# A change to a kernel

A Trainium2 kernel in Tile. Each change is traced through the code before it is run; then its result is given, and at the end why.

## The inputs

From the reference program:

~~~python
D_MODEL = 2048
BATCH = 1
SEQ = 256
DEPTH = 2
N_MIXERS = 2
N_LAYERS_A = (DEPTH + N_MIXERS - 1) // N_MIXERS
N_LAYERS_B = DEPTH // N_MIXERS
CHUNK = 64
EPS = 1e-6
A_HEADS = 8
A_DV = D_MODEL // A_HEADS
A_DK = A_DV // 2
A_QK = A_HEADS * A_DK
A_V = A_HEADS * A_DV
A_IN = 2 * A_QK + 2 * A_V + 4 * A_HEADS
B_EXPAND = 128
B_HEADS = D_MODEL // B_EXPAND
B_DK = B_EXPAND
B_DV = D_MODEL // B_HEADS
B_F = B_HEADS * B_DK
B_V = B_HEADS * B_DV
B_IN = 3 * B_F + 2 * B_V
D_FF = 5504
CONV_W = 3
kernel_name = "hybrid_mlstm_hgrn2_convglu_encoder"
_drawn_inputs = setup_inputs
def setup_inputs(seed: int = 0) -> dict:
    key = jax.random.key(seed)
    ks = jax.random.split(key, 20)
    f32 = jnp.float32
    nrm = lambda k, shape, scale: jax.random.normal(k, shape, f32) * scale
    i_bias = -3.0 + 0.1 * jax.random.normal(ks[0], (N_LAYERS_A, 2, A_HEADS), f32)
    f_bias = jnp.linspace(3.0, 6.0, A_HEADS, dtype=f32) + 0.1 * jax.random.normal(ks[1], (N_LAYERS_A, 2, A_HEADS), f32)
    b_gate = jnp.stack([i_bias[:, 0], f_bias[:, 0], i_bias[:, 1], f_bias[:, 1]], axis=1).reshape(N_LAYERS_A, 4 * A_HEADS)
    return {
        "x": jax.random.normal(ks[2], (BATCH, SEQ, D_MODEL), f32),
        "norm_mix_g": 1.0 + nrm(ks[3], (DEPTH, D_MODEL), 0.02),
        "norm_ffn_g": 1.0 + nrm(ks[4], (DEPTH, D_MODEL), 0.02),
        "mlstm_w_in": nrm(ks[5], (N_LAYERS_A, D_MODEL, A_IN), D_MODEL ** -0.5),
        "mlstm_b_gate": b_gate,
        "mlstm_head_g": 1.0 + nrm(ks[6], (N_LAYERS_A, A_V), 0.02),
        "mlstm_w_out": nrm(ks[7], (N_LAYERS_A, A_V, D_MODEL), A_V ** -0.5),
        "hgrn_w_in": nrm(ks[8], (N_LAYERS_B, D_MODEL, B_IN), D_MODEL ** -0.5),
        "hgrn_lb": nrm(ks[9], (DEPTH, B_F), 0.5),
        "hgrn_head_g": 1.0 + nrm(ks[10], (N_LAYERS_B, B_V), 0.02),
        "hgrn_w_out": nrm(ks[11], (N_LAYERS_B, B_V, D_MODEL), B_V ** -0.5),
        "ffn_w_up": nrm(ks[12], (DEPTH, D_MODEL, 2 * D_FF), D_MODEL ** -0.5),
        "ffn_conv_w": nrm(ks[13], (DEPTH, CONV_W, D_FF), CONV_W ** -0.5),
        "ffn_conv_b": nrm(ks[14], (DEPTH, D_FF), 0.02),
        "ffn_w_down": nrm(ks[15], (DEPTH, D_FF, D_MODEL), D_FF ** -0.5),
        "final_g": 1.0 + nrm(ks[16], (D_MODEL,), 0.02),
    }
def setup_inputs(seed=0):
    import zlib
    import numpy as np
    out = dict(_drawn_inputs(seed))
    spreads = {}
    factors = {'mlstm_head_g': 3.77,
     'hgrn_head_g': 21.318,
     'ffn_conv_b': 3.556,
     'final_g': 8.444,
     'norm_ffn_g': 3.522}
    for name, (base, spread) in spreads.items():
        noise = np.random.default_rng([zlib.crc32(name.encode()), seed]).standard_normal(out[name].shape)
        drawn = base * np.exp(spread * noise) if base else spread * noise
        out[name] = __import__('jax').numpy.asarray(drawn.astype(out[name].dtype))
    for name, factor in factors.items():
        out[name] = (out[name] * factor).astype(out[name].dtype)
    return out
~~~

## The kernel

This version passes the check below. Parts that the changes do not touch are left out, as marked.

~~~python
from contextlib import ExitStack
import numpy as np
import concourse.bass as bass
import concourse.tile as tile
from concourse import mybir
F32 = mybir.dt.float32
F32R = mybir.dt.float32r
I32 = mybir.dt.int32
AF = mybir.ActivationFunctionType
ALU = mybir.AluOpType
PSUM = bass.MemoryType.PSUM
P = 128
T = 256
D = 2048
KT = D // P
FT = 5504 // P
FA = 22
FB = FT - FA
AH = 8
BH = 16
EPS = 1e-6
QSCALE = 128 ** -0.5
BIG = 1.0e4
NEG = -3.0e38
_COLS = [
    ("mix_g", 2 * KT), ("ffn_g", 2 * KT), ("a_head_g", KT), ("b_head_g", KT),
    ("lb", 2 * KT), ("b_gate", 1), ("conv_b", 2 * FT), ("conv_w", 2 * 3 * FT),
]
OFF, _n = {}, 0
for _name, _w in _COLS:
    OFF[_name] = _n
    _n += _w
NPP = _n
STEP = 1.9
SPREAD = 2.4
LOOK = 3
RAW = 3
WB = 4
MORE = 2
MIX = 5
# ... lines 41 to 49 stand in the diff
QUAD = 32
TMS = (0, 4, 8, 11, 15, 18, 21)
LEVELS = (1, 2, 4, 8, 16, 32, 64)
FINE = 5
C_ID, C_MF, C_MB, C_SUM, C_LV = 0, 128, 384, 640, 768
MASKS = C_LV - C_MF
NCST = C_LV + FINE * QUAD
def trunk_kernel(ctx, tc, xT, x_d, fg_d, pp_d, cst_d, w_gate, w_first, w_aq, w_ak, w_av, w_ao, w_aout, w_ao2,
                 w_bq, w_bv, w_bg, w_bout, w_bo2, w_up, w_d0, w_d1, w_d3, out, mscr, tscr):
    nc = tc.nc
    act, dve, pool, pe = nc.scalar, nc.vector, nc.gpsimd, nc.tensor
    keep = ctx.enter_context(tc.tile_pool(name="keep", bufs=1))
    wpool = ctx.enter_context(tc.tile_pool(name="wpool", bufs=1))
    ev = ctx.enter_context(tc.tile_pool(name="ev", bufs=1))
    psm = ctx.enter_context(tc.tile_pool(name="psm", bufs=4, space=PSUM))
    psa = ctx.enter_context(tc.tile_pool(name="psa", bufs=4, space=PSUM))
    pp = keep.tile([P, NPP], F32, name="pp")
    ident = keep.tile([P, P + 32], F32, name="ident")[:, 0:P]
    ones = keep.tile([P, P], F32, name="ones")
    pad = keep.tile([P, 8], F32, name="pad")
    hmx = keep.tile([P, 2], F32, name="mhalf")
    hm = keep.tile([P, 2, D], F32, name="hm")
    def col(name, i):
        o = OFF[name] + i
        return pp[:, o:o + 1]
    def aux(name):
        return psa.tile([P, 512], F32, tag="aux", name=name)
    class Side:
        def __init__(self):
            self.now, self.jobs = 0.0, []
        def push(self, gen):
            self.jobs.append([gen, self.now])
# ... lines 82 to 86 left out
        def tick(self, dt):
            self.now += dt
            for job in list(self.jobs):
                if job[1] <= self.now:
                    self.step(job)
        def until(self, ready):
            while not ready():
                assert self.jobs
                for job in list(self.jobs):
# ... lines 96 to 98 left out
    side, held = Side(), []
    class Chunk:
        def __init__(self, kind, src, nk, x, done, before=None, last=False, swap=(), first=False, paced=False, fixed=False):
            self.last, self.swap, self.first, self.paced, self.fixed = last, swap, first, paced, fixed
            self.kind, self.src, self.nk, self.x, self.done, self.before = kind, src, nk, x, done, before
            self.width = {"fm": 256, "tm": 512, "st": 512}[kind]
    pin = tc.keep_in_program_order
    turns = dict(w=0, t=0)
    def load_raw(src, b0, b1, start=nc.sync.dma_start):
        raw = wpool.tile([P, 2048], F32, tag="raw", bufs=RAW, name="raw")
        start(raw[:, :b1 - b0], src[:, b0:b1])
        return raw
    def split_weights(chunks):
        def parts(r, m, pin=lambda ins: ins, more=None):
# ... lines 113 to 117 left out
            wh, wl = (where.tile([P, 1024], F32R, tag=n, bufs=bufs, name=n) for n in ("wh", "wl"))
            pin(act.copy(wh[:, :m], r))
            pin(dve.tensor_tensor(wl[:, :m], r, wh[:, :m].bitcast(F32), ALU.subtract))
            return wh, wl
        first, loaded = chunks[0], []
        raws = first.load(loaded, chunks[1])
        for k in range(KT):
            for i in range(k, k + 2 if k else 1) if k % 2 == 0 else ():
                first.x(i, pin)
            wh, wl = parts(raws[k], 512, pin)
            if k == 1:
                first.x(1, pin)
            yield wh, wl, 1
        for ch in chunks[1:]:
# ... lines 132 to 135 left out
            for b0 in range(0, total, 2048):
                b1 = min(total, b0 + 2048)
                raw = loaded.pop(0) if loaded else load_raw(ch.src, b0, b1, late if ch.paced else nc.sync.dma_start)
                for c0 in range(0, b1 - b0, 1024):
                    m = min(1024, b1 - b0 - c0)
                    at = b0 + c0 if ch is chunks[1] else total
                    if at == 0:
                        first.gate()
                    if at < LOOK * 1024:
                        wh, wl = parts(raw[:, c0:c0 + m], m, pin)
                    elif ch is chunks[2] and b0 == c0 == 0:
                        wh, wl = parts(raw[:, c0:c0 + m], m, first.behind_v)
                    else:
                        wh, wl = parts(raw[:, c0:c0 + m], m)
# ... lines 150 to 155 left out
    def split_squares(ch, parts):
        units, raws, kept = (ch.nk + 1) // 2, {}, {}
        side.until(lambda: all(ch.waits))
        def raw(u):
            if u not in raws and u < units:
                n = 1536 if u in ch.stored else min(2048, 1024 * ch.nk - 2048 * u)
                raws[u] = load_raw(ch.src, 2048 * u, 2048 * u + n)
# ... lines 163 to 167 left out
        def combine(u):
            r, T = raw(u), temporary(ch.pool, "T")
            B11, B22, B21, B12 = (r[:, j * 512:(j + 1) * 512] for j in range(4))
            T2, T3, T4 = (T[:, j * 512:(j + 1) * 512] for j in range(3))
            for x, y, out in ((B12, B22, T3), (B12, B11, B12), (B22, B12, T2), (B21, T2, T4)):
                dve.tensor_tensor(out, x, y, ALU.subtract)
            kept[u] = T
        for u in range(units):
            r = raw(u)
            yield *parts(r[:, 0:1024], 1024, more=ch.pool), 1
            if u + 1 in ch.seven and u + 1 not in ch.stored:
                combine(u + 1)
            if u in ch.seven:
# ... lines 181 to 183 left out
            if u in ch.seven:
                yield *parts(kept[u][:, 1024:1536], 512, more=ch.pool), 1
    def banks():
        return [psm.tile([P, 512], F32, tag="mm", name="mm") for _ in range(2)]
    def squares_by_seven(ch, fetch, ready):
        P1, P6, P7, P5 = psm_ = banks() + banks()
        C11, C12, C21, C22 = psa_ = [aux("pc") for _ in range(4)]
        begun = set()
        held.append(ch)
        def product(ps, x, w, stop, pin=lambda ins: ins, bank=None):
            (xh, xl), (wh, wl) = x, w
            bank = bank or id(ps)
            for i, (a, b) in enumerate(((xh, wh), (xh, wl), (xl, wh))):
                pin(pe.matmul(ps, a, b, start=bank not in begun, stop=stop and i == 2))
# ... lines 198 to 202 left out
        def ending(u0):
            while len(ready) < ch.nk - 2 * u0:
                fetch()
            for t in range(2):
                c, todo, left = (C11, C12, C21, C22)[2 * t:2 * t + 2], [], iter(ready)
                for k in range(2 * u0, ch.nk, 2):
                    p, x0 = next(left)[:2], half(ch.x(k), t)
                    todo += [(0, x0, block(p, 0))]
                    if k + 1 == ch.nk:
                        todo += [(1, x0, block(p, 1))]
                        break
                    q, x1 = next(left)[:2], half(ch.x(k + 1), t)
                    todo += [(1, x1, block(p, 1)), (0, x1, block(q, 0)), (1, x0, block(q, 1))]
                if t:
                    todo.sort(key=lambda o: o[0])
                end = [max(i for i, o in enumerate(todo) if o[0] == j) for j in range(2)]
                tail = [o for o in todo if o[0]] if t else []
                for i, (j, x, w) in enumerate(todo[:len(todo) - len(tail)]):
                    product(c[j], x, w, i == end[j], pin)
                if t:
                    rest, n = psm.tile([P, 512], F32, tag="mm", name="rest"), len(tail) - 1
                    for i, (_, x, w) in enumerate(tail):
                        product(c[1][:, 0:256], x, [v[:, 0:256] for v in w], i == n, pin, id(c[1]))
                    for i, (_, x, w) in enumerate(tail):
                        product(rest[:, 0:256], x, [v[:, 256:512] for v in w], i == n, pin, id(rest))
                    c = (*c, rest)
                ch.half(c, t)
        units, last = (ch.nk + 1) // 2, max(ch.seven)
        alone = max(set(range(units)) - set(ch.seven))
        for u in range(units):
            if ch.last and u == units - END:
                ending(u)
                held.pop()
                return
            fetch()
            p = ready.pop(0)
            end = u == units - 1
            if 2 * u + 1 == ch.nk:
                x = ch.x(2 * u)
                for ps, t, w in ((C11, 0, 0), (C12, 0, 1), (C21, 1, 0), (C22, 1, 1)):
                    product(ps, half(x, t), block(p[:2], w), True)
                side.tick(2.7)
                break
            x0, x1 = ch.x(2 * u), ch.x(2 * u + 1)
            A11, A21, A12, A22 = half(x0, 0), half(x0, 1), half(x1, 0), half(x1, 1)
            def products(*them):
                for ps, x, w in them:
                    product(ps, x, w, u == last if ps in psm_ else end)
                    side.tick(0.65)
            def piece():
                fetch()
                q = ready.pop(0)[:2]
                return block(q, 0), block(q, 1)
            B11, B22 = block(p[:2], 0), block(p[:2], 1)
            if u in ch.seven:
                S1, S3, S2, S4 = ch.sums(u)
                products((P1, A11, B11))
                if not end:
                    products((C12, S4, B22))
# ... lines 262 to 281 stand in the diff
        held.pop()
        ch.done(psa_)
    def stream(chunks):
        pieces = split_weights(chunks)
        ready = []
        def fetch():
            p = next(pieces, None)
            if p is not None:
                ready.append(p)
        for _ in range(LOOK):
            fetch()
        for ch in chunks:
            if ch.before:
                ch.before()
            if ch.kind == "st":
                squares_by_seven(ch, fetch, ready)
                continue
            ps = banks()
            k = 0
            while k < ch.nk:
                fetch()
                wh, wl, n = ready.pop(0)
                if ch.kind == "fm":
                    ops = [(kk, f, part) for kk in range(n) for f in range(2) for part in "hl"]
                    for i in ch.swap:
                        i -= 2 * k
                        if 0 <= i < 2 * n - 1:
                            ops[2 * i + 1:2 * i + 3] = ops[2 * i + 2], ops[2 * i + 1]
                    hold = pin if ch.fixed else lambda ins: ins
                    for kk, f, part in ops:
                        x = ch.x(k + kk)
                        c = kk * ch.width + f * P
                        if part == "h":
                            hold(pe.matmul(ps[f], wh[:, c:c + P], x, start=k + kk == 0, stop=False))
                            continue
                        if f:
                            side.tick(0.65)
                        hold(pe.matmul(ps[f][:, 0:T], wl[:, c:c + P], x[:, 0:T], start=False, stop=k + kk == ch.nk - 1))
                    k += n
                    continue
                for kk in range(n):
                    x = ch.x(k)
                    st, sp = k == 0, k == ch.nk - 1
                    c = slice(kk * 512, (kk + 1) * 512)
                    ops = [(t, i) for t in range(2) for i in range(3)]
                    if ch.first and k in (0, 2):
                        ops.sort(key=lambda o: (0, 2, 1)[o[1]])
                    for t, i in ops:
                        a, w = ((0, wh), (0, wl), (T, wh))[i]
                        pe.matmul(ps[t], x[:, a + t * P:a + (t + 1) * P], w[:, c], start=st and i == 0, stop=sp and i == 2)
                    side.tick(1.3)
                    k += 1
            ch.done(ps)
    def split(dst, src, gcol, pin=lambda ins: ins):
        pin(act.activation(dst[:, 0:T], src, AF.Copy, scale=gcol))
        pin(dve.scalar_tensor_tensor(dst[:, T:2 * T], src, gcol, dst[:, 0:T].bitcast(F32), ALU.mult, ALU.subtract))
    def fm_sum(mp, ps, dst):
        b = mp.tile([P, T], F32, tag="b", bufs=3, name="b")
        act.copy(b, ps[:, T:2 * T])
        dve.tensor_tensor(dst, ps[:, 0:T], b, ALU.add)
    def fm_scaled(mp, ps, R, dst, scale=None):
        fm_sum(mp, ps, dst)
        if scale is None:
            dve.tensor_tensor(dst, dst, R, ALU.mult)
        else:
# ... lines 347 to 352 stand in the diff
            self.xs, self.rc_, self.R_ = [None] * KT, None, None
        def take(self, k, src, g=None, *pin):
            self.xs[k] = keep.tile([P, 2 * T], F32R, tag=f"xt{k}", name=f"xt{k}")
            split(self.xs[k], src, col(self.g, self.o + k) if g is None else g, *pin)
        def squares(self, c, pin=lambda ins: ins):
            if c == 0:
                self.ss = ev.tile([P, 2, 4], F32, tag="ss8", bufs=2, name="ss8")
            cs = slice(512 * c, 512 * c + 512)
            for t in range(2):
                square(hm[:, t, cs], self.ss[:, t, c:c + 1], pin)
        def total(self, pin=lambda ins: ins):
            ss = self.ss
            pin(dve.tensor_tensor(ss[:, :, 0:2], ss[:, :, 0:2], ss[:, :, 2:4], ALU.add))
            pin(dve.tensor_tensor(ss[:, :, 0:1], ss[:, :, 0:1], ss[:, :, 1:2], ALU.add))
        def add(self, c):
            self.squares(c)
            side.push(self.turn(c))
        def turn(self, c):
            yield 2.5
            while held and not held[-1].rest:
                yield 1.0
            for k0 in (4 * c, 4 * c + 2):
                pz = psm.tile([P, 512], F32, tag="mm", name="pz") if held else aux("pz")
                for k in (k0, k0 + 1):
                    for t in range(2):
                        o = (k - k0) * T + t * P
                        pe.transpose(pz[:, o:o + P], hm[:, t, k * P:(k + 1) * P], ident)
                for k in (k0, k0 + 1):
                    self.take(k, pz[:, (k - k0) * T:(k - k0 + 1) * T])
                yield 1.0
            if c == 3:
                self.total()
                self.finish()
                self.spread()
        def finish(self):
            sums = [self.ss[:, t, 0:1] for t in range(2)]
            rc = ev.tile([P, 2], F32, tag="rc", bufs=2, name="rc")
            for t in range(2):
                dve.tensor_scalar(rc[:, t:t + 1], sums[t], 1.0 / D, EPS, ALU.mult, ALU.add)
# ... lines 392 to 398 stand in the diff
            for t in range(2):
                pe.matmul(pr[:, t * P:(t + 1) * P], ones[:, 0:P], dg[:, t * P:(t + 1) * P], start=True, stop=True)
            self.R_ = ev.tile([P, T], F32, tag="R", bufs=1, name="R")
            act.copy(self.R_, pr[:, 0:T])
        @property
        def R(self):
            side.until(lambda: self.R_ is not None)
            return self.R_
        @property
        def rc(self):
            side.until(lambda: self.rc_ is not None)
            return self.rc_
        def x(self, k):
            side.until(lambda: self.xs[k] is not None)
            return self.xs[k]
    class FinalNorm:
        def begin(self, mp):
            small = mp.tile([P, 64], F32, name="fss")
            self.ss = small[:, 0:8].rearrange("p (a b) -> p a b", a=2)
            self.rc = small[:, 8:10]
        def load(self):
            self.g = [keep.tile([P, 512], F32, tag=f"xt{c}", name=f"fg{c}") for c in range(4)]
            for c in range(4):
                pool.dma_start(self.g[c], fg_d[:, c * 512:(c + 1) * 512].broadcast_to([P, 512]))
        def add(self, c):
            cs = slice(512 * c, 512 * c + 512)
            for t in range(2):
                square(hm[:, t, cs], self.ss[:, t, c:c + 1])
            side.push(self.scale(c))
        def scale(self, c):
# ... lines 429 to 465 left out
    def square(src, total, pin=lambda ins: ins):
        jk = ev.tile([P, 512], F32, tag="jk", bufs=1, name="jk")
        pin(act.activation(jk, src, AF.Square, accum_out=total))
    def head_scale(ss, width):
        rs = ev.tile([P, 2], F32, tag="rs", bufs=6, name="rs")
# ... lines 471 to 473 left out
    def project(wsrc, nk, x, norm):
        def done(c):
            def f_(ps):
# ... lines 477 to 479 left out
                if norm is not None:
                    norm.add(c)
            return f_
        return [Chunk("tm", wsrc(c), nk, x, done(c)) for c in range(4)]
    def slot(j, name, more=None):
        where = keep if j < KT else more
        return where.tile([P, 2 * T], F32R, tag=f"yt{j}", name=f"{name}{j}")
    def token_sums(mp, i, a, b, S, last=None):
        m = 384 if last else 512
        sx = mp.tile([P, 2 * m], F32R, tag=f"sx{i}", name="sx")
        for i, (x, y, op) in enumerate(((a[:, P:T], b[:, P:T], ALU.add), (a[:, P:T], a[:, 0:P], ALU.subtract),
                                        (S[:, 0:P], a[:, 0:P], ALU.subtract), (b[:, 0:P], S[:, 2 * P:3 * P], ALU.subtract))):
            dve.tensor_tensor(S[:, i * P:(i + 1) * P], x, y, op)
        act.copy(sx[:, 0:m], S[:, 0:m])
        dve.tensor_tensor(sx[:, m:2 * m], S[:, 0:m], sx[:, 0:m].bitcast(F32), ALU.subtract)
        if last:
            act.copy(last[0], S[:, m:512])
            dve.tensor_tensor(last[1], S[:, m:512], last[0].bitcast(F32), ALU.subtract)
        return [(sx[:, i * P:(i + 1) * P], sx[:, m + i * P:m + (i + 1) * P]) for i in range(m // P)] + ([last] if last else [])
    def pair(src, nk, c0, x, sums, norm, seven):
        def part(t, c):
            o = 512 * (c0 + c)
            return hm[:, t, o:o + 512]
        def mid(ps):
            P1, P6, P7, P5 = ps
            u = ev.tile([P, 512], F32, tag="jk", bufs=1, name="u")
            act.copy(u, P1)
            dve.tensor_tensor(part(0, 0), part(0, 0), P1, ALU.add)
            dve.tensor_tensor(u, u, P6, ALU.add)
            dve.tensor_tensor(part(0, 1), part(0, 1), P5, ALU.add)
            dve.tensor_tensor(part(0, 1), part(0, 1), u, ALU.add)
            dve.tensor_tensor(part(1, 1), part(1, 1), P5, ALU.add)
            dve.tensor_tensor(u, u, P7, ALU.add)
            pool.tensor_tensor(part(1, 0), part(1, 0), u, ALU.add)
            pool.tensor_tensor(part(1, 1), part(1, 1), u, ALU.add)
        def done(ps):
            for c in range(2):
                for t in range(2):
                    h = part(t, c)
                    dve.tensor_tensor(h, h, ps[2 * t + c], ALU.add)
                if norm is not None and c == 0:
                    norm.add(c0)
            if norm is not None:
                side.push(second())
        def second():
            yield 3.0
            norm.add(c0 + 1)
        ch = Chunk("st", src, nk, x, done)
        ch.mid, ch.seven, ch.sums = mid, seven, sums
        ch.stored, ch.waits, ch.pool, ch.ends, ch.rest = {}, (), None, False, False
        return ch
    def prepare(tiles, todo, first, period, finished, start, ahead):
        loaded = []
        def load(i):
            if i < len(todo):
                r = tiles(i)
                for j in range(2):
# ... lines 537 to 542 stand in the diff
            load(1)
        for i, (_, dst) in enumerate(todo):
# ... lines 545 to 551 stand in the diff
            if ahead:
                load(i + 2)
            yield period / 3
            if not ahead:
                load(i + 1)
        finished.append(True)
    early = ([], []), ([], [])
    def prepare_early(mp, layer, first, period):
        todo, finished = early[layer]
        side.push(prepare(lambda i: [mp.tile([P, 1024], F32, tag=f"p{j}", name="praw") for j in range(2)],
                          todo, first, period, finished, late, False))
    def store(ch, src, u, todo):
        ch.stored[u] = tscr[turns["t"]]
        turns["t"] += 1
        todo.append((src[:, 2048 * u:2048 * (u + 1)], ch.stored[u]))
    def mixed(w, w2, x, norm, close, layer=None):
        c0, _, _, c3 = project(lambda c: w[c // 3], KT, x, norm)
        op, SX, first = ExitStack(), {}, c0.done
        def sums(u):
            side.until(lambda: u in SX)
            return SX[u]
        two = pair(w2, KT, 1, x, sums, norm, SEVEN_MIX)
        if layer is not None:
            for u in SEVEN_MIX:
                store(two, w2, u, early[layer][0])
            two.waits = [early[layer][1]]
        def token():
            for i, u in enumerate(SEVEN_MIX):
                f = temporary(two.pool, "f")
                for j in range(2):
                    y = x(2 * u + j).bitcast(F32)
                    dve.tensor_tensor(f[:, j * T:(j + 1) * T], y[:, 0:T], y[:, T:2 * T], ALU.add)
                SX[u] = token_sums(two.pool, i, f[:, 0:T], f[:, T:2 * T], f[:, 2 * T:4 * T])
                yield 5.0
        def done(ps):
            side.drain()
            close()
            two.pool = op.enter_context(tc.tile_pool(name="op", bufs=1))
            two.pool.tile([P, LEAD], F32, name="lead")
            first(ps)
            side.push(token())
        c0.done, c3.before = done, op.close
        return [c0, two, c3]
    def mlstm(norm, nxt):
# ... lines 596 to 605 left out
        box = {}
        def load(loaded, follower):
            raws = [keep.tile([P, 512], F32, tag=f"yt{k}", name=f"raw{k}") for k in range(KT)]
            def w(k):
                pin(nc.sync.dma_start(raws[k], w_first[:, k * 512:(k + 1) * 512]))
# ... lines 611 to 616 left out
            for k in range(2, KT, 2):
                pin(nc.sync.dma_start(gx[:, KT + k * T:KT + (k + 2) * T], xT[:, KT + k * T:KT + (k + 2) * T]))
# ... lines 619 to 621 left out
            for b in (0, 2048):
                r = wpool.tile([P, 2048], F32, tag="raw", bufs=RAW, name="raw")
                loaded.append(r)
                for c in (0, 1024):
                    late(r[:, c:c + 1024], follower.src[:, b + c:b + c + 1024])
# ... lines 627 to 633 left out
        def first_x(k, pin=None):
            if pin is not None:
                norm.take(k, hx[:, k], gx[:, k:k + 1], pin)
            return norm.xs[k]
        def begin():
# ... lines 639 to 641 left out
            mp = box["mp"] = stack.enter_context(tc.tile_pool(name="ml", bufs=1))
# ... lines 643 to 646 left out
        def gates(gs):
            with tc.tile_pool(name="gt", bufs=1) as gp:
                R = norm.R
                gz = gp.tile([P, T], F32, name="gz")
                pg = aux("pg")
                pe.matmul(pg[:, 0:T], SUM, gs, start=True, stop=True)
# ... lines 653 to 664 left out
                dve.scalar_tensor_tensor(e, u, 1.0, e, ALU.subtract, ALU.subtract)
                dve.reciprocal(u, u)
                dve.tensor_tensor(e, e, u, ALU.mult)
                dve.tensor_tensor(lf, xf, l, ALU.subtract)
# ... lines 669 to 674 left out
                scan(B[f_, 126::-1], ones[f_, 0:127], lf[f_, 127:0:-1], 0.0, ALU.mult, ALU.subtract)
                scan(B[b_, 127::-1], ones[b_, 0:128], lf[b_, 127::-1], 0.0, ALU.mult, ALU.add)
                scan(B[b_, 129:256], ones[b_, 0:127], lf[b_, 128:255], 0.0, ALU.mult, ALU.subtract)
# ... lines 678 to 680 left out
                dve.tensor_tensor(C[:, 1:T + 1], gz[0:H], B, ALU.subtract)
                dve.tensor_tensor(C[f_, 0:1], lf[f_, 0:1], B[f_, 0:1], ALU.subtract)
                dve.tensor_tensor(C[b_, T + 1:T + 2], lf[b_, T - 1:T], B[b_, T - 1:T], ALU.subtract)
# ... lines 684 to 687 left out
                def turn():
# ... lines 689 to 692 left out
                    act.copy(box["cc"], pt[:, 0:P].rearrange("p (a b) -> p a b", a=2))
# ... lines 694 to 701 left out
        def two_parts(ps, name, scale=None):
            z = box["mp"].tile([P, T], F32, tag="qk", bufs=2, name="qk")
            zs = box["mp"].tile([P, 2 * T], F32R, tag=name, bufs=2, name=name)
            fm_scaled(box["mp"], ps, norm.R, z, scale)
            act.copy(zs[:, 0:T], z)
            dve.tensor_tensor(zs[:, T:2 * T], z, zs[:, 0:T].bitcast(F32), ALU.subtract)
            return zs
        def weights(hd):
# ... lines 710 to 714 left out
            W = mp.tile([P, 768], F32, tag="W", bufs=2, name="W")
            for lo, hi, s, dr, t0, mk in segs:
                cs = cc[:, s, dr * 32 + hd:dr * 32 + hd + 1]
                dve.scalar_tensor_tensor(W[:, lo:hi], Mb[:, dr, t0:t0 + hi - lo], cs, mk, ALU.subtract, ALU.max)
            act.activation(W, W, AF.Exp, scale=-1.0)
            return W
        def head(st, j):
            mp, emn = box["mp"], box["emn"]
            hd = 2 * st["pr"] + j
            q, k, V, W = st["q"][j], st["k"][j], st["V"], st["W"][j]
# ... lines 725 to 728 left out
            for lo, hi, s, dr, t0, mk in segs:
                dve.tensor_tensor(W[:, lo:hi], W[:, lo:hi], S[:, s * T + t0:s * T + t0 + hi - lo], ALU.mult)
            Wh = mp.tile([P, 768], F32R, tag="Wh", bufs=2, name="Wh")
            Wl = mp.tile([P, 768], F32R, tag="Wl", bufs=2, name="Wl")
            act.copy(Wh, W)
            dve.tensor_tensor(Wl, W, Wh.bitcast(F32), ALU.subtract)
# ... lines 735 to 752 left out
            for t in range(2):
                jk = ev.tile([P, 512], F32, tag="jk", bufs=1, name="jk")
                act.activation(jk[:, 0:T], y[:, t], AF.Square, accum_out=ss[:, t:t + 1])
# ... lines 756 to 774 left out
        chunks = []
        for pr in range(AH // 2):
            st = dict(pr=pr, y=[None, None], W=[None, None])
            def done_v(ps, pin=lambda ins: ins, st=st):
                Vh, Vl = box["V"]
                for t in range(2):
                    v, sc = ps[t].rearrange("p (a b) -> p a b", a=2), norm.rc[:, t:t + 1]
                    pin(act.activation(Vh[:, t, :, 0:256], v, AF.Copy, scale=sc))
                    pin(dve.scalar_tensor_tensor(Vl[:, t, :, 0:256], v, sc, Vh[:, t, :, 0:256].bitcast(F32),
                                                 ALU.mult, ALU.subtract))
                st["V"] = (Vh, Vl)
            def done_q(ps, st=st):
                st["q"] = [two_parts(ps[j], "q", QSCALE) for j in range(2)]
                for j in range(2):
                    st["W"][j] = weights(2 * st["pr"] + j)
            def done_k(ps, st=st):
                st["k"] = [two_parts(ps[j], "k") for j in range(2)]
                for j in range(2):
                    side.push(head(st, j))
            def done_o(ps, st=st):
                sg = box["mp"].tile([P, 2, 512], F32, tag="sg", bufs=1, name="sg")
                for t in range(2):
                    act.activation(sg[:, t], ps[t], AF.Sigmoid, scale=norm.rc[:, t:t + 1])
                st["sg"] = sg
                side.push(finish(st))
            def gate():
                pin(dve.tensor_tensor(gw, gw, gx[:, 0:KT].unsqueeze(2).broadcast_to([P, KT, GATES]), ALU.mult))
            def sums():
                for c in range(4):
                    norm.squares(c, pin)
                norm.total(pin)
            def done_first(ps, done_v=done_v):
                pq = aux("pq")
# ... lines 808 to 817 stand in the diff
                prepare_early(box["mp"], 0, 62.0, 25.0)
            last = {}
            def note(ins):
                last[ins.ins.engine] = ins.ins.name
                return pin(ins)
            def behind_v(ins):
                tc.add_manual_dep(ins.ins, last[ins.ins.engine],
                                  mybir.DependencyInfo(mybir.DependencyClass.NoSync, mybir.DependencyReason.DATA),
                                  reason="order")
                return ins
            def start(gs):
                yield 6.0
                norm.spread()
                yield 1.0
                gates(gs)
            if pr == 0:
                chunks.append(Chunk("tm", w_first, KT, first_x, done_first, first=True))
                chunks[0].load, chunks[0].gate, chunks[0].sums, chunks[0].behind_v = load, gate, sums, behind_v
            else:
                chunks.append(Chunk("tm", w_av[pr - 1], KT, norm.x, done_v, paced=True))
            chunks.append(Chunk("fm", w_aq[pr], KT, norm.x, done_q, swap=((), (2,), (1,), (2,))[pr], paced=pr > 0))
            chunks.append(Chunk("fm", w_ak[pr], KT, norm.x, done_k, paced=pr > 0))
            chunks.append(Chunk("tm", w_ao[pr], KT, norm.x, done_o, paced=pr > 0))
        def yx(k):
            side.until(lambda: YT[k] is not None)
            return YT[k]
        return chunks + mixed(w_aout, w_ao2, yx, nxt, stack.close)
    def hgrn(norm, nxt):
        YT = [None] * KT
        stack = ExitStack()
        box = {}
        def begin():
            mp = box["mp"] = stack.enter_context(tc.tile_pool(name="hg", bufs=1))
# ... lines 851 to 860 left out
            for i in range(2):
                dve.tensor_tensor(t0[:, i], raw[:, i], t1, ALU.subtract)
# ... lines 863 to 868 left out
            dve.tensor_tensor(lb, lb, t0[:, 0], ALU.subtract)
            dve.tensor_scalar(oml, lb, -1.0, 1.0, ALU.mult, ALU.add)
        def blocks(z, h):
            return bass.AP(z.tensor, z.offset, [list(z.ap[0]), [640, 2], [2 * h, T // (2 * h)], [T + h, 2], [1, h]])
        def gview(g, n, h):
            return bass.AP(g.tensor, g.offset + 1, [list(g.ap[0]), [n, 2], [2, n // 2], [n - 1, 2], [0, h]])
        def take(hd, what, ps):
            mp = box["mp"]
            st = heads[hd]
            if what == 0:
                st["q"] = mp.tile([P, T], F32, tag="q", bufs=2, name="q")
                fm_scaled(mp, ps, norm.R, st["q"], box["oml"][:, hd:hd + 1])
# ... lines 881 to 885 left out
            KZ, QZ, G = st["QK"][:, 0:512], st["QK"][:, 640:1152], st["G"]
            z = mp.tile([P, T], F32, tag="z", bufs=2, name="z")
            fm_scaled(mp, ps, norm.R, z)
# ... lines 889 to 900 left out
        def head(hd):
# ... lines 902 to 905 left out
            QK = st["QK"]
# ... lines 907 to 910 left out
            def gather(h):
# ... lines 912 to 917 left out
                act.copy(m, blocks(QK, h))
# ... lines 919 to 924 left out
            def both(ps):
# ... lines 926 to 931 left out
            for li, h in enumerate(LEVELS):
                two, by = blocks(QK, h), gview(G, n, h)
                for j in range(2):
                    dve.tensor_tensor(two[:, j], two[:, j], by[:, j], ALU.mult)
                if h < 64:
                    ms.append(gather(2 * h))
# ... lines 938 to 940 left out
                    G = G2
# ... lines 942 to 952 left out
            for j in range(4):
                o = slice(j * QUAD, (j + 1) * QUAD)
                act.copy(AD[o], both(pa[o, 0:T])[:, :, o])
            for i in range(FINE):
                dve.copy_predicated(AD, mask[i], both(pd[:, i * 64:(i + 1) * 64]))
            act.copy(AT, pa.rearrange("p (a b) -> p a b", a=4))
            for j in range(4):
                o = slice(j * QUAD, (j + 1) * QUAD)
                act.copy(AT[o, 0:2, o], AD[o])
# ... lines 962 to 972 left out
            act.copy(y, py[:, 0:T])
            for t in range(2):
                jk = ev.tile([P, 512], F32, tag="jk", bufs=1, name="jk")
                act.activation(jk[:, 0:P], y[:, t * P:(t + 1) * P], AF.Square, accum_out=ss[:, t:t + 1])
# ... lines 977 to 994 left out
        heads = [dict() for _ in range(BH)]
        chunks, vs, gs, fs = [], [], [], []
        for qd in range(BH // 4):
            four = dict()
            def done_v(ps, four=four):
                four["V"] = box["mp"].tile([P, 2, 512], F32, tag="V", bufs=1, name="V")
                for t in range(2):
                    act.activation(four["V"][:, t], ps[t], AF.Copy, scale=norm.rc[:, t:t + 1])
            def done_g(ps, four=four, qd=qd):
                sg = four["sg"] = box["mp"].tile([P, 2, 512], F32, tag="sg", bufs=1, name="sg")
                for t in range(2):
                    act.activation(sg[:, t], ps[t], AF.Sigmoid, scale=norm.rc[:, t:t + 1])
                    dve.scalar_tensor_tensor(sg[:, t], ps[t], norm.rc[:, t:t + 1], sg[:, t], ALU.mult, ALU.mult)
                side.push(finish(qd, four))
            vs.append(Chunk("tm", w_bv[qd], KT, norm.x, done_v, begin if qd == 0 else None, paced=True))
            gs.append(Chunk("tm", w_bg[qd], KT, norm.x, done_g, paced=True))
            for i in range(6):
# ... lines 1012 to 1016 left out
                fs.append(Chunk("fm", w_bq[n], KT, norm.x, done_i, swap=(2, 13) if n in TMS else (4, 15), paced=True))
            for j in range(4):
                heads[4 * qd + j]["qd"] = four
        for n, ch in enumerate(fs):
            if n in TMS:
                i = TMS.index(n)
                chunks.append((vs, gs)[i % 2][i // 2])
            chunks.append(ch)
        chunks.append(gs[3])
# ... lines 1026 to 1028 left out
        return chunks + mixed(w_bout, w_bo2, yx, nxt, stack.close, 1)
    def ffn(layer, norm, nxt):
        stack = ExitStack()
        ending = isinstance(nxt, FinalNorm)
        box = {}
        chunks, pairs, lists = [], [], []
        def begin():
            box["mp"] = stack.enter_context(tc.tile_pool(name="ff", bufs=1))
            box["mp"].tile([P, LEAD], F32, name="lead")
            for ch in pairs:
                ch.pool = box["mp"]
            if ending:
                nxt.begin(box["mp"])
        def done_up(f, i, GT, SX, seven, other):
            def go(ps):
                mp, R = box["mp"], norm.R
                avc = temporary(mp, "avc")
                a, v, c = (avc[:, j * T:(j + 1) * T] for j in range(3))
                for z, p in ((a, ps[0]), (v, ps[1])):
                    act.copy(z, p[:, T:2 * T])
                    dve.tensor_tensor(z, p[:, 0:T], z, ALU.add)
                av = avc[:, 0:2 * T].rearrange("p (a b) -> p a b", a=2)
                dve.tensor_tensor(av, av, R.unsqueeze(1).broadcast_to([P, 2, T]), ALU.mult)
                cw = [col("conv_w", (layer * 3 + w) * FT + f) for w in range(3)]
                act.activation(c, a, AF.Identity, bias=col("conv_b", layer * FT + f), scale=cw[1])
                dve.scalar_tensor_tensor(c[:, 1:T], a[:, 0:T - 1], cw[0], c[:, 1:T], ALU.mult, ALU.add)
                dve.scalar_tensor_tensor(c[:, 0:T - 1], a[:, 1:T], cw[2], c[:, 0:T - 1], ALU.mult, ALU.add)
                act.activation(c, c, AF.Gelu)
                dve.tensor_tensor(c, c, v, ALU.mult)
                g = slot(i, "g", mp)
# ... lines 1059 to 1073 stand in the diff
        for part, (f0, nf) in enumerate(((0, FA), (FA, FB))):
            GT, SX, todo, finished, sevens = [], {}, [], [], SEVEN[2 * layer + part]
            lists.append((todo, finished))
            def prep(todo=todo, finished=finished, nf=nf):
                if not pairs[0].pool:
# ... lines 1079 to 1093 stand in the diff
                    if n:
                        ch.waits.append(finished)
                    left = left[n:]
                assert not left
# ... lines 1098 to 1107 stand in the diff
                    chunks[-2].before, chunks[-1].half = nxt.load, nxt.half
                else:
                    chunks[-1].ends = True
        return chunks, stack.close
    pool.memset(ones, 1.0)
    pool.memset(hmx, -0.5)
    pool.memset(pad, 0.0)
    pool.memset(pad[:, 0:4:2], 1.0)
    idle = aux("idle")
    for i in range(90):
        o = i % 4 * QUAD
        pe.matmul(idle[o:o + QUAD, 0:53], ones[:, 0:QUAD], ones[:, 0:53], start=True, stop=True)
    n0, n1, n2, n3 = Norm("mix_g", 0), Norm("ffn_g", 0), Norm("mix_g", KT), Norm("ffn_g", KT)
    nf = FinalNorm()
    chunks = mlstm(n0, n1)
    c, close0 = ffn(0, n1, n2)
    chunks += c
    c = hgrn(n2, n3)
    b = c[0].before
    def swap():
        close0()
        b()
    c[0].before = swap
    chunks += c
    c, close1 = ffn(1, n3, nf)
    chunks += c
    stream(chunks)
    close1()
def _cols(w, width):
    K, N = w.shape
# ... lines 1138 to 1151 left out
        same = (s // (2 * h) == t // (2 * h)) & (s // h != t // h)
        c[:, C_LV + i * QUAD:C_LV + (i + 1) * QUAD] = same[:QUAD, :QUAD][np.arange(P) % QUAD]
    return c
def layout(x, norm_mix_g, norm_ffn_g, mlstm_w_in, mlstm_b_gate, mlstm_head_g, mlstm_w_out, hgrn_w_in, hgrn_lb,
# ... lines 1156 to 1177 left out
    return dict(
# ... lines 1179 to 1181 left out
        pp=np.ascontiguousarray(np.concatenate([parts[n] for n, _ in _COLS], axis=1)),
# ... lines 1183 to 1194 left out
def build(nc, ins, out_shape=(2, P, D), **kw):
    ap = {k: nc.dram_tensor("in_" + k, a.shape, mybir.dt.from_np(a.dtype), kind="ExternalInput").ap()
          for k, a in ins.items()}
    out = nc.dram_tensor("out", out_shape, F32, kind="ExternalOutput").ap()
    mscr = nc.dram_tensor("mscr", (64, T), F32, kind="Internal").ap()
    tscr = nc.dram_tensor("tscr", (len(SEVEN_MIX) + sum(len(s) for pairs in SEVEN for s in pairs), P, 2048), F32, kind="Internal").ap()
# ... lines 1201 to 1206 left out
def kernel(**inputs):
    import concourse.bacc as bacc
    from concourse.bass_utils import run_bass_kernel_spmd
    ins = layout(**inputs)
    nc = bacc.Bacc("TRN2", target_bir_lowering=False, num_devices=1, dynamic_dma_scratch_size=SCRATCH)
    build(nc, ins)
    r = run_bass_kernel_spmd(nc, [{"in_" + k: a for k, a in ins.items()}], core_ids=[0])
    got = r.results[0]["out"]
    return np.ascontiguousarray(got).reshape(1, T, D)
~~~

## The check

Each version is built for the chip and then run in the instruction-level simulator with its race detector on. The run must end, and the outputs must be finite and agree with the reference within bounds. A version can fail by a data race, a semaphore race, a deadlock, NaN or inf, wrong values, a read of memory that it has not written, or a refusal by the build. The simulator fills memory that was never written with NaN and refuses most reads of bytes that still belong to an earlier tile. Tile gives a tile its slot at its first write; tiles of one tag take their slots in the order in which the code first writes them, while other ready work may be reordered; a deadlock over slots is found when the kernel is built. The race detector takes semaphore waits and drains, with what follows from them, as order. Queue order serves between TensorE's matmuls and transposes, except in the row-tile case below; on another engine it does not order a compute instruction's write after an earlier compute instruction's read, whatever the distance. It also counts as data races, when nothing orders them, two engines on one PSUM bank and 32-partition quadrant, reads included; two matmuls from different row tiles of one tiling mode into one bank and quadrant; and two Pool instructions in which different Q7 cores both read or both write the same 16 partitions, the cores being counted from each operand's start partition. A wait on an engine's compute instruction covers its earlier compute instructions. Most reads of SBUF or PSUM bytes last written under another tensor's name are refused, padding included.

## Change 1, to the kernel above

~~~diff
--- before.py
+++ after.py
@@ -41,9 +41,10 @@
 LEAD = 48
 TEMP = 3
 GATES = 4 * AH
-SEVEN = (range(1, 11), range(1, 11)), (range(1, 10), range(1, 9)), (range(1, 11), range(1, 11)), (range(1, 10), range(1, 8))
+SEVEN = (range(1, 10), range(1, 11)), (range(1, 9), range(1, 9)), (range(1, 10), range(1, 11)), (range(1, 9), range(1, 8))
+FLY = (2,), (5,), (2,), ()
 FIRST = 6
-SPLIT = 2, 1
+SPLIT = (0, 2, 5), (0, 2, 5)
 END = 3
 SCRATCH = 4096
 SEVEN_MIX = (2, 4, 6)
@@ -262,20 +263,21 @@
                 T2, T3 = piece()
                 products((P6, S2, T2), (P7, S3, T3))
                 B21, T1 = piece()
+                if not end:
+                    products((C11, A12, B21))
                 products((P5, S1, T1))
+                T4, _ = piece()
+                if not end:
+                    products((C21, A22, T4))
                 if u == last:
                     ch.mid(psm_)
                     ch.rest = ch.ends
                 if end:
-                    products((C12, S4, B22))
-                products((C11, A12, B21))
-                T4, _ = piece()
-                products((C21, A22, T4))
+                    products((C12, S4, B22), (C11, A12, B21), (C21, A22, T4))
                 continue
             B21, B12 = piece()
-            both = [(C11, (A11, B11), (A12, B21)), (C12, (A11, B12), (A12, B22)),
-                    (C21, (A21, B11), (A22, B21)), (C22, (A21, B12), (A22, B22))]
-            for ps, (x, w), (y, v) in [both[i] for i in ((3, 1, 0, 2) if u == 0 else range(4))]:
+            for ps, (x, w), (y, v) in ((C11, (A11, B11), (A12, B21)), (C12, (A11, B12), (A12, B22)),
+                                       (C21, (A21, B11), (A22, B21)), (C22, (A21, B12), (A22, B22))):
                 product(ps, x, w, False)
                 product(ps, y, v, end or ps is C22 and u == alone)
                 side.tick(1.3)
@@ -347,6 +349,8 @@
             dve.scalar_tensor_tensor(dst, dst, scale, R, ALU.mult, ALU.mult)
     def late(dst, src):
         tc.keep_in_program_order(nc.sync.dma_start(dst, src))
+    def aside(dst, src):
+        tc.keep_in_program_order(pool.dma_start(dst, src))
     class Norm:
         def __init__(self, gname, goff):
             self.g, self.o = gname, goff
@@ -392,7 +396,7 @@
             pool.tensor_tensor(rc, rc, hmx, ALU.pow)
             self.rc_ = rc
         def spread(self):
-            dg = ev.tile([P, T], F32, tag="dg", bufs=1, name="dg")
+            dg = ev.tile([P, 512], F32, tag="jk", bufs=1, name="dg")[:, 0:T]
             for t in range(2):
                 dve.tensor_scalar(dg[:, t * P:(t + 1) * P], ident, self.rc_[:, t:t + 1], None, ALU.mult)
             pr = aux("pr")
@@ -537,6 +541,7 @@
                     start(r[j], todo[i][0][:, j * 1024:(j + 1) * 1024])
                 loaded.append(r)
         put = start if ahead else nc.sync.dma_start
+        hold = pin if ahead else lambda ins: ins
         yield first
         load(0)
         if ahead:
@@ -545,7 +550,7 @@
             yield period / 2
             B11, B22, B21, B12 = (loaded[i][j // 2][:, j % 2 * 512:(j % 2 + 1) * 512] for j in range(4))
             for x, y, out in ((B12, B22, B22), (B12, B11, B12), (B11, B22, B11), (B21, B11, B21)):
-                dve.tensor_tensor(out, x, y, ALU.subtract)
+                hold(dve.tensor_tensor(out, x, y, ALU.subtract))
                 yield period / 24
             for j in range(2):
                 put(dst[:, j * 1024:(j + 1) * 1024], loaded[i][j])
@@ -808,10 +813,10 @@
                 for k in range(KT):
                     o = k % 4 * GATES
                     pin(pe.matmul(pq[o:o + GATES, 0:T], gw[:, k], hx[:, k], start=k < 4, stop=k >= KT - 4))
-                gs = ev.tile([P, 512], F32, tag="jk", name="gs")[:, 0:T]
-                act.copy(gs, pq[:, 0:T])
                 startup.close()
                 begin()
+                gs = box["mp"].tile([P, 768], F32, tag="W", bufs=2, name="gs")[:, 0:T]
+                act.copy(gs, pq[:, 0:T])
                 norm.finish()
                 done_v(ps, note)
                 side.push(start(gs))
@@ -1059,15 +1064,12 @@
                 act.copy(g[:, 0:T], c)
                 dve.tensor_tensor(g[:, T:2 * T], c, g[:, 0:T].bitcast(F32), ALU.subtract)
                 GT.append(g)
-                if i % 2 and i // 2 in seven:
-                    n = seven.index(i // 2)
+                if i % 2 and (i // 2 in seven or i // 2 in other):
+                    n = i // 2 - 1
                     z = GT[i - 1][:, P:T], GT[i - 1][:, T + P:2 * T]
-                    if i // 2 not in other:
-                        if "spare" not in SX:
-                            SX["spare"] = [mp.tile([P, 768], F32R, tag=f"sx{len(seven)}", name="sx"), 0]
-                        o = SX["spare"][1]
-                        z = [SX["spare"][0][:, o + j * P:o + (j + 1) * P] for j in range(2)]
-                        SX["spare"][1] += T
+                    if not (i // 2 in seven and i // 2 in other):
+                        y = mp.tile([P, T], F32R, tag="sy", name="sy")
+                        z = y[:, 0:P], y[:, P:T]
                     SX[i // 2] = token_sums(mp, n, box["c"], c, avc[:, 0:2 * T], z)
                 box["c"] = c
             return go
@@ -1079,15 +1081,15 @@
                     begin()
                 side.push(prepare(lambda i: [box["mp"].tile([P, 1024], F32, tag=("wh", "wl")[i % 2], bufs=MORE, name="praw")
                                              for _ in range(2)],
-                                  todo, 18.0, (nf * 10.4 - 26.0) / len(todo), finished, pool.dma_start, True))
+                                  todo, 18.0, (nf * 10.4 - 26.0) / len(todo) - 2.5, finished, aside, True))
             for i in range(nf):
                 chunks.append(Chunk("fm", w_up[layer, f0 + i], KT, norm.x, done_up(f0 + i, i, GT, SX, *sevens),
                                     prep if i == 0 else None,
                                     swap=(0, 2) if part and i == 0 else (3,) if f0 + i == 1 else (), paced=True,
                                     fixed=part + i > 0))
-            def two(src, c0, norm, seven, shares, GT=GT, SX=SX, nf=nf):
+            def two(src, c0, norm, seven, fly, shares, GT=GT, SX=SX, nf=nf):
                 ch = pair(src, nf, c0, lambda k: GT[k], lambda u: SX[u], norm, seven)
-                ch.waits, left = [], list(seven)
+                ch.waits, left = [], [u for u in seven if u not in fly]
                 for n, (todo, finished) in zip(shares, [early[layer]] + lists):
                     for u in left[:n]:
                         store(ch, src, u, todo)
@@ -1098,10 +1100,10 @@
                 pairs.append(ch)
                 return ch
             w0, w1 = w_d0[layer][:, f0 * 1024:(f0 + nf) * 1024], w_d3[layer] if part else w_d1[layer]
-            m, n = map(len, sevens)
-            chunks.append(two(w0, 0, nxt if part else None, sevens[0], (0, 0, m) if part else (FIRST, m - FIRST)))
-            chunks.append(two(w1, 2, nxt if part and not ending else None, sevens[1],
-                              (0, SPLIT[layer], n - SPLIT[layer]) if part else (0, n)))
+            fly = FLY[2 * layer + part]
+            m, n = (len(set(seven) - set(fly)) for seven in sevens)
+            chunks.append(two(w0, 0, nxt if part else None, sevens[0], fly, (0, 0, m) if part else (FIRST, m - FIRST)))
+            chunks.append(two(w1, 2, nxt if part and not ending else None, sevens[1], fly, SPLIT[layer] if part else (0, n)))
             if part:
                 chunks[-1].last = ending
                 if ending:
~~~

### Trace

1. Hunks in order.
 - Constants: `SEVEN` shortened in four of eight entries; `FLY`, three-part `SPLIT`.
 - `squares_by_seven`: C11 moves before P5, the T4 piece and C21 before `ch.mid`; unit 0 opens banks C11, C12, C21, C22 instead of C22 first.
 - `aside`: Pool DMA kept in order.
 - `spread`: `dg` moves from its own tag to `jk` (bufs=1).
 - `prepare`: DVE subtractions pinned when `ahead`.
 - `done_first`: `gs` moves from `jk` to tag `W` (bufs=2) of the `ml` pool, after `startup.close()` and `begin()`.
 - `done_up`: `n = i // 2 - 1`, new tag `sy`, spare slot gone.
 - `prep`: period less 2.5, `aside`. `two`: `fly` units are not stored.

2. Shares. Does `assert not left` hold?
 - Layers 0 and 1, part 0: `m = 9 - 1 = 8`, shares (6, 2); `n = 10 - 1 = 9`, shares (0, 9).
 - Layer 0 part 1: fly (5,), `m = 7` by (0, 0, 7), `n = 7` by (0, 2, 5).
 - Layer 1 part 1: fly empty, `m = 8` by (0, 0, 8), `n = len(range(1,8)) = 7` by (0, 2, 5).
 All come out empty. `lists` has one entry in part 0 and two in part 1, so `zip` pairs every share. `tscr` is sized by all of SEVEN and fewer are stored.

3. Periods. Layer 0: part 0's todo is 2 + 9 + 2 = 13, so 202.8/13 − 2.5 = 13.1; part 1's is 7 + 5 = 12, so 192.4/12 − 2.5 = 13.5. Layer 1 part 1 has 8 + 5 = 13, giving 12.3. All are positive, and `side.until(lambda: all(ch.waits))` forces completion anyway.

4. Unit loop, FA pair 0: nk=22, units=11, seven 1..9, last=9, alone=10.
 - u=0 takes the plain path: each bank starts with `start=bank not in begun`.
 - u=5: P1, C12, P6, P7, C11, P5, C21. Pieces are popped as first, T2/T3, B21/T1, T4, the same sequence as before; only products between pops move, and each uses a piece already popped.
 - u=9: P's stop with `u == last`, then `mid`.
 - u=10 is plain with end true, so every second product stops; C22 stops too.
 Pair 1 has seven 1..10: u=10 is last and end, the three C products run after `mid`, and C22 stopped at alone=0. C22 has no product in a seven unit, so that is its final one.

5. FB pairs: nk=21. Seven 1..8 gives last=8; u=9 is plain, without stop; u=10 has `2 * u + 1 == ch.nk` and stops all four. The final pair (seven 1..7) runs `mid` at u=7 and `ending(8)` at u=8. All accumulation groups close.

6. Does `mid` race now that C21 precedes it? It reads P banks only, C21 writes an aux bank, and two live PSUM tiles never share a bank. All P matmuls are emitted before `mid`.

7. `done_up` sums. Does S4 overwrite an A21 that is still needed? In a seven unit A21 is unused, so `GT[i-1][:, P:T]` is free only if both pairs use seven.
 - Part 0, u=10 is in `other` only: `sy`; pair 0's plain u=10 finds A21 intact.
 - Layer 1 part 1, u=8 is in `seven` only: `sy`; the `ending(8)` reads x(16) intact.
 - Layer 0 part 1: all shared, no `sy`.
 So there is at most one `sy` per part. In layer 1 the second `sy` follows part 0's pairs in code, so its slot wait points backwards. Every unit in either range gets an SX entry: tags sx0..sx9, ten, which was already the largest number.

8. Space. `sy` adds 256 × 4 = 1024 bytes in `ff`; `dg` removes 1024 bytes from `ev`. Net zero at `ff`; `W` does not grow. The whole total cannot be formed from the printed lines.

9. `dg` in `jk`, one slot: could it deadlock? It is written by DVE and read by PE with no yield between, but `pr = aux("pr")` needs a PSUM slot. Could C11..C22 hold all four? `spread` is reached from `turn(3)`. For the last pair, `held.pop()` precedes `ch.done`, and `second` adds chunk 3 later; the next chunks there are `tm`/`fm`. For `mixed`, c3 is a `tm` chunk after the pair, with `up` chunks next. So no held pair covers it. Other `jk` users (`u`, `square`, the head squares) are each used without a yield.

10. Had `gs` stayed in `jk`, it would live across `yield 6.0` into `spread`, and `dg` would wait on `gs` whose read comes later in code. Moving `gs` to `W` removes that. Does `W` bring the same cycle? Its two slots are taken by `gs` and then `weights(0)`; `weights(1)` waits for `pe.matmul(pg[:, 0:T], SUM, gs, ...)`. `weights` uses `cc`, and `box["cc"]` is written inside `gates(gs)` after that matmul. The lines of `weights` that fetch `cc` are left out, but its use of `cs = cc[...]` needs `gates` emitted first. Hence the read precedes the third W in code.

11. Is `gs` written before it is read? `act.copy(gs, pq[:, 0:T])` covers 128 rows (four groups of 32) and T columns. It now waits for startup's bytes to be freed, whose readers (`hx`, `gw` matmuls) are already emitted. Operands are legal: ACT reads PSUM and writes SBUF.

12. `aside` and `hold`: do pins close a cycle? `load(i+2)` reuses the two slots of item i, freed by the stores of i, which precede it on Pool's kept order. Subtractions wait for earlier loads. The first load waits for `wh`/`wl` readers in earlier pairs. Every edge points backwards in code; a period change moves interleaving only.

13. FLY units run `combine(u+1)`, the path `mlstm`'s unstored SEVEN_MIX already takes: T3 = B12−B22, T1 in place in B12, T2 = B22−T1, T4 = B21−T2. `prepare` gives the same: B11 − T3 = B11 − B12 + B22 = T2, then T4 = B21 − T2. `ch.pool` is set in `begin` before the pair. How stored units fetch their T parts (slots of `raw` and `temporary` around a mix of stored and fly) is left out.

14. Unit 0's bank order: does a side job take an aux bank between C11 and C22? While `held` is non-empty `pz` uses `psm`, and `prepare` uses no PSUM. None does in the printed lines.

15. Weighing: no fault was found. The riskiest new accesses are `dg` in the single `jk` slot, closed by its unbroken write and read plus the move of `gs`, and the A21 reuse, closed by `if not (i // 2 in seven and i // 2 in other)`. What remains is slot behaviour in omitted lines. The forecast is a pass.

Verdict before the run: it passes the check (chance of passing: 82 in 100).

### Result

The version passed the check. It also gave the right result on a Trainium2 chip.

## Why change 1 passed

A near version deadlocked:

~~~text
DeadlockException: Deadlock detected!
Tile dg_578 (needed by I-579, InstTensorScalarPtr from kernel.py::401) is waiting for a slot of tag 'jk' of pool 'ev' (bufs=1); all of that tag's slots are held by gs_494.
Tile qk_780 (needed by I-784, InstTensorTensor from kernel.py::343) is waiting for a slot of tag 'qk' (without tag= or offset=, a tile's tag is its name) of pool 'ml' (bufs=2); all of that tag's slots are held by qk_660, qk_668.
Tile mm_1237 (needed by I-1243, InstMatmult from kernel.py::317) is waiting for a slot of tag 'mm' (without tag= or offset=, a tile's tag is its name) of pool 'psm' (bufs=4); all of that tag's slots are held by mm_1069, mm_1070, mm_694, mm_695.
[cut]
~~~

From that version to this one:

~~~diff
--- before.py
+++ after.py
@@ -814,8 +814,8 @@
                     o = k % 4 * GATES
                     pin(pe.matmul(pq[o:o + GATES, 0:T], gw[:, k], hx[:, k], start=k < 4, stop=k >= KT - 4))
-                gs = ev.tile([P, 512], F32, tag="jk", name="gs")[:, 0:T]
-                act.copy(gs, pq[:, 0:T])
                 startup.close()
                 begin()
+                gs = box["mp"].tile([P, 768], F32, tag="W", bufs=2, name="gs")[:, 0:T]
+                act.copy(gs, pq[:, 0:T])
                 norm.finish()
                 done_v(ps, note)
~~~

The easiest place to break is the single `jk` slot of pool `ev`, which now also holds `dg`. `norm.spread()` writes `dg` there, and `start(gs)` calls it before `gates(gs)`. The last printed reader of `gs` is `pe.matmul(pg[:, 0:T], SUM, gs, ...)`, inside `gates`.

The near version kept `gs` under `jk`. Its message says `dg_578` waits for a slot of tag `jk` (bufs=1) held by `gs_494`. Releasing `gs` needs the `pg` matmul. `pg` is an `aux` tile written after `pr` in code, and tiles of one tag are first written in code order. The matmul into `pr` reads `dg`, so the cycle closes there; of that cycle the printed part of the message names only the wait of `dg` on `gs`, and its `qk` and `mm` waits are likely consequences.

The line that prevents it is `gs = box["mp"].tile([P, 768], F32, tag="W", bufs=2, name="gs")[:, 0:T]`. `gs` takes one of two `W` slots and `weights(0)` the other. `weights(1)` needs the first slot back, but `weights` reads `cc`, which `gates` writes after the `pg` matmul, so that wait points backwards in code. The tile stands after `begin()`, which creates `box["mp"]`.

The deciding rule, slots granted at first write and in code order within a tag, comes from the stated check.

The trace in hindsight. The forecast was right. Step 10 decided it: it foresaw that `gs` left in `jk` would make `dg` wait on a read that comes later in code, which is the near version's first message line, and it tested the new tag `W` for the same cycle. Step 10 relied partly on the unprinted lines of `weights` that fetch `cc`, step 11 on where `startup`'s bytes lie, and step 13 left open how stored and fly units share slots. The pass settles those doubts for this build, as it does the space total that step 8 could not form.

To carry over. When a tile moves to a tag with one slot, list every tile of that tag that stays live across a `yield`, and check that its last reader is emitted before the new tile's first write and does not itself need that tile's result or a later slot of a shared tag.
